# A change to a kernel

A Trainium2 kernel in raw Bass. Each change is traced through the code before it is run; then its result is given, and at the end why.

## The inputs

From the reference program:

~~~python
D_MODEL = 1024
BATCH = 1
SEQ = 256
DEPTH = 2
GRID_W = 64
HEAD_DIM = 64
N_HEADS_TOTAL = D_MODEL // HEAD_DIM
GROUP_HEADS = N_HEADS_TOTAL // 4
GROUP_KV_HEADS = GROUP_HEADS // 2
GQA_GROUP = GROUP_HEADS // GROUP_KV_HEADS
MIX_WIDTH = 4 * GROUP_HEADS * HEAD_DIM
ROPE_THETA = 10000.0
NORM_EPS = 1e-6
Q_BLOCK = 128
NEG_INF = -1e30
NA_WIN_ROWS = 8
NA_WIN_COLS = 16
MLA_Q_RANK = D_MODEL // 4
MLA_KV_RANK = D_MODEL // 8
MLA_NOPE = HEAD_DIM
MLA_ROPE = HEAD_DIM // 2
MLA_V = HEAD_DIM
SW_WINDOW = 128
D_FF = 2816
CONV_W = 3
SPLIT_SIZES = (
    GROUP_HEADS * HEAD_DIM, GROUP_HEADS * HEAD_DIM, GROUP_HEADS * HEAD_DIM,
    MLA_Q_RANK, MLA_KV_RANK, MLA_ROPE,
    GROUP_HEADS * HEAD_DIM, GROUP_KV_HEADS * HEAD_DIM, GROUP_KV_HEADS * HEAD_DIM,
    GROUP_HEADS * HEAD_DIM, GROUP_KV_HEADS * HEAD_DIM, GROUP_KV_HEADS * HEAD_DIM,
)
IN_COLS = sum(SPLIT_SIZES)
HEAD_DIM_2 = D_MODEL // 16
SB_HEADS = 6
ML_HEADS = 6
SG_GROUPS = 4
IN_WIDTH = sum(IN_SIZES)
def setup_inputs(seed=0):
    out = dict(first_inputs(seed))
    for name, value in second_inputs(seed + 1).items():
        if name != "x":
            out[name + "_2"] = value
    return out
def setup_inputs(seed=0):
    import zlib
    import numpy as np
    out = dict(_drawn_inputs(seed))
    spreads = {}
    factors = {'mla_q_gain': 2.866,
     'ax_q_gain': 3.139,
     'ax_k_gain': 3.065,
     'sw_sink': 8.0,
     'conv_b': 4.167,
     'norm1_g_2': 4.338,
     'sb_qn_g_2': 8.0,
     'sb_kn_g_2': 8.0,
     'ml_conv_b_2': 8.0,
     'ml_i_b_2': 64.0,
     'sg_vn_g_2': 8.0,
     'sg_b_2': 8.0,
     'out_g_2': 5.346,
     'norm2_g_2': 8.0}
    for name, (base, spread) in spreads.items():
        noise = np.random.default_rng([zlib.crc32(name.encode()), seed]).standard_normal(out[name].shape)
        drawn = base * np.exp(spread * noise) if base else spread * noise
        out[name] = jnp.asarray(drawn.astype(out[name].dtype))
    for name, factor in factors.items():
        out[name] = (out[name] * factor).astype(out[name].dtype)
    return out
~~~

## The kernel

This version passes the check below. Parts that the changes do not touch are left out, as marked.

~~~python
from collections import namedtuple
from contextlib import ExitStack
import numpy as np
import concourse.bass as bass
from concourse import mybir
F32 = mybir.dt.float32
F32R = mybir.dt.float32r
BF16 = mybir.dt.bfloat16
U32 = mybir.dt.uint32
ALU = mybir.AluOpType
ACT = mybir.ActivationFunctionType
AX = mybir.AxisListType.X
P = 128
T = 256
NT = T // P
D = 1024
# ... lines 17 to 28 left out
NF = FF // P
# ... lines 30 to 52 left out
def build(nc, a, out, dbg=None, blocks=(1, 2)):
    with ExitStack() as ctx:
        sb = lambda name, shape, dt=F32: ctx.enter_context(nc.sbuf_tensor(name, shape, dt))
        X = sb("X", [P, NT, D])
        CON = sb("CON", [P, NCONST])
        ZERO = sb("ZERO", [P, 512], BF16)
# ... lines 59 to 64 left out
        ARENA = sb("ARENA", [P, ARENA_N + 2 * KD * T])
        part_tensors = {}
        bank = [ctx.enter_context(nc.psum_tensor(f"bank{i}", [P, 512], F32)) for i in range(8)]
# ... lines 68 to 71 left out
        def S(name):
            if name not in semaphores:
                semaphores[name] = nc.alloc_semaphore(name)
                numbers_used.add(semaphores[name].num)
            return semaphores[name]
# ... lines 77 to 93 left out
        def shaped(at, *shape):
            n = int(np.prod(shape))
            ap = arena(at, n)
            strides = [int(np.prod(shape[i + 1:])) for i in range(len(shape))]
            return view(ap, *zip(strides, shape))
# ... lines 99 to 111 left out
        def pool_rstd(pool, ss, scale, n):
            nc.gpsimd.tensor_scalar(ss, ss, scale, EPS, ALU.mult, ALU.add)
# ... lines 114 to 117 left out
        def norm_to_ht(tag, l, which, xn_at, junk_at, extra_loads=None, raw=None):
            xn = shaped(xn_at, NT, D)
            junk = shaped(junk_at, NT, D)
            ss = STAT[:, 0:NT]
            def gain(k):
                return GAINS[:, which, l, k:k + 1]
            with nc.Block() as b:
# ... lines 125 to 129 left out
                def _(act):
                    for t in range(NT):
                        nc.scalar.activation(junk[:, t, :], X[:, t, :], ACT.Square,
                                             accum_out=ss[:, t:t + 1]).then_inc(S(tag + "_squares"), 1)
                    for k in range(KD):
                        act.wait_ge(S(tag + "_turned"), k + 1)
                        if raw is not None and k % 2 == 0:
                            nc.scalar.mul(raw[:, k, :], bank[k][:, 0:T], gain(k))
                        nc.scalar.mul(HT_HI[:, k, :], bank[k][:, 0:T], gain(k)).then_inc(S(tag + "_hi"), 1)
# ... lines 139 to 144 left out
                def _(dve):
                    for t in range(NT):
                        dve.wait_ge(S(tag + "_rstd"), t + 1)
                        nc.vector.tensor_scalar(xn[:, t, :], X[:, t, :], ss[:, t:t + 1], None, ALU.mult
                                                ).then_inc(S(tag + "_xn"), 1)
                    for k in range(KD):
                        dve.wait_ge(S(tag + "_hi"), k + 1)
                        if raw is not None and k % 2 == 1:
                            nc.vector.tensor_scalar(raw[:, k, :], bank[k][:, 0:T], gain(k), None, ALU.mult)
                        nc.vector.scalar_tensor_tensor(HT_LO[:, k, :], bank[k][:, 0:T], gain(k), HT_HI[:, k, :],
                                                       ALU.mult, ALU.subtract)
                @b.tensor
                def _(pe):
                    turn_all(pe, tag, xn)
# ... lines 159 to 205 left out
                        linear_load(sp, tag, w_view, raw_at, chunks, q)
                @b.scalar
                def _(act):
                    for n in range(n_units):
                        c, k = n // KD, n % KD
                        if k % 2 == 0:
                            act.wait_ge(S(f"{tag}_w_loaded{n // 2 % PIECES}"), 16 * (n // 2 // PIECES + 1))
                        if n >= UNITS:
                            act.wait_ge(S(tag + "_used"), n - UNITS + 1)
                        nc.scalar.copy(unit(n)[0], raw(n)).then_inc(S(tag + "_hi"), 1)
                        if k == 3 and c >= 1:
                            empty(act, nc.scalar.copy, "act", c - 1)
                    empty(act, nc.scalar.copy, "act", len(chunks) - 1)
                @b.vector
                def _(dve):
                    for n in range(n_units):
                        c, k = n // KD, n % KD
                        dve.wait_ge(S(tag + "_hi"), n + 1)
                        nc.vector.tensor_tensor(unit(n)[1], raw(n), unit(n)[0], ALU.subtract
                                                ).then_inc(S(tag + "_lo"), 1)
                        if k == 3 and c >= 1:
                            empty(dve, nc.vector.tensor_copy, "dve", c - 1)
                    empty(dve, nc.vector.tensor_copy, "dve", len(chunks) - 1)
                    if extra_dve:
                        extra_dve(dve)
                @b.tensor
                def _(pe):
                    for n in range(n_units):
                        c, k = n // KD, n % KD
                        kind, n0, w, d0 = chunks[c]
                        pe.wait_ge(S(tag + "_lo"), n + 1)
                        hi, lo = unit(n)
                        for m, (cc, i) in enumerate(fills):
                            if cc != c:
                                continue
                            if k == 0 and m >= 8:
                                pe.wait_ge(S(f"{tag}_taken_{('act', 'dve')[m % 2]}"), (m - 8) // 2 + 1)
                            tok = slice(i * P, (i + 1) * P)
                            if kind == "rows":
                                last = mm3(bank[m % 8][:, 0:w], HT_HI[:, k, tok], HT_LO[:, k, tok], hi, lo,
                                           k == 0, k == KD - 1)
                            else:
                                last = mm3(bank[m % 8][:, 0:T], hi[:, tok], lo[:, tok], HT_HI[:, k, :],
                                           HT_LO[:, k, :], k == 0, k == KD - 1)
                        last.then_inc(S(tag + "_used"), 1)
        def add_normed(tag, m, gain, gain_sem, junk, last_x_store=None):
            ss = STAT[:, 0:NT]
            with nc.Block() as b:
                @b.scalar
                def _(act):
                    for t in range(NT):
                        nc.scalar.activation(junk[:, t, :], m[:, t, :], ACT.Square,
                                             accum_out=ss[:, t:t + 1]).then_inc(S(tag + "_squares"), 1)
                @b.gpsimd
                def _(pool):
                    pool.wait_ge(S(tag + "_squares"), NT)
                    pool_rstd(pool, ss, 1.0 / D, NT).then_inc(S(tag + "_rstd"), 1)
                @b.vector
                def _(dve):
                    dve.wait_ge(S(tag + "_rstd"), 1)
                    dve.wait_ge(S(gain_sem), 16)
                    for t in range(NT):
                        nc.vector.scalar_tensor_tensor(m[:, t, :], m[:, t, :], ss[:, t:t + 1], gain,
                                                       ALU.mult, ALU.mult)
                    dve.drain()
                    nc.vector.tensor_tensor(X[:, :, :], X[:, :, :], m[:, :, :], ALU.add)
        def rope(dve, x1, x2, y1, y2, cos, sin, t1, t2):
            tt = nc.vector.tensor_tensor
            dve.drain()
            tt(t1, x1, cos, ALU.mult)
            tt(t2, x2, sin, ALU.mult)
            dve.drain()
            tt(y1, t1, t2, ALU.subtract)
            dve.drain()
            tt(t1, x2, cos, ALU.mult)
            tt(t2, x1, sin, ALU.mult)
            dve.drain()
# ... lines 283 to 289 stand in the diff
                for t in range(NT):
# ... lines 291 to 297 stand in the diff
                    pool.wait_ge(S(tag + "_squares"), 2 * t + 2)
                    nc.gpsimd.tensor_scalar(rstd[:, t:t + 1], ss[:, 2 * t:2 * t + 1], ss[:, 2 * t + 1:2 * t + 2], EPS,
                                            ALU.add, ALU.add)
                    pool.drain()
                    nc.gpsimd.tensor_tensor(rstd[:, t:t + 1], rstd[:, t:t + 1], HALF[:, 0:1], ALU.pow
                                            ).then_inc(S(tag + "_rstd"), 1)
            def dve(dve):
                dve.wait_ge(*done)
                dve.wait_ge(S(gain_sem), 16)
                for t in range(NT):
                    for n in (1, 0):
                        if n == 0:
                            dve.wait_ge(S(tag + "_squares"), 2 * t + 1)
                        cols = slice(n * 512, (n + 1) * 512)
                        nc.vector.tensor_tensor(mg[:, t, cols], out_bank[t][n][:, :], gain[:, cols], ALU.mult
                                                ).then_inc(S(tag + "_scaled"), 1)
                dve.drain()
                for t in range(NT):
                    dve.wait_ge(S(tag + "_rstd"), t + 1)
                    nc.vector.scalar_tensor_tensor(X[:, t, :], mg[:, t, :], rstd[:, t:t + 1], X[:, t, :],
                                                   ALU.mult, ALU.add).then_inc(S(tag + "_x"), 1)
            def banks_read(pe):
                pe.wait_ge(S(tag + "_squares"), 2 * NT)
                pe.wait_ge(S(tag + "_scaled"), 2 * NT)
            return stage(act=act, pool=pool, dve=dve, banks_read=banks_read)
        def pre_norm(tag, x_ready, l, which, xn, banks_read=None):
            ss = STAT[:, 120:122]
            def gain(k):
                return GAINS[:, which, l, k:k + 1]
            def act_squares(act):
                for t in range(NT):
                    act.wait_ge(*x_ready(t))
                    nc.scalar.activation(xn[:, t, :], X[:, t, :], ACT.Square, scale=D ** -0.5,
                                         accum_out=ss[:, t:t + 1]).then_inc(S(tag + "_squares"), 1)
            def act_high(act):
                for k in range(KD):
                    act.wait_ge(S(tag + "_turned"), k + 1)
                    nc.scalar.mul(HT_HI[:, k, :], bank[(k + 4) % 8][:, 0:T], gain(k)).then_inc(S(tag + "_hi"), 1)
            def pool(pool):
                for t in range(NT):
                    pool.wait_ge(S(tag + "_squares"), t + 1)
                    nc.gpsimd.tensor_scalar(ss[:, t:t + 1], ss[:, t:t + 1], EPS, None, ALU.add)
                    pool.drain()
                    nc.gpsimd.tensor_tensor(ss[:, t:t + 1], ss[:, t:t + 1], HALF[:, 0:1], ALU.pow
                                            ).then_inc(S(tag + "_rstd"), 1)
            def dve_scale(dve):
                for t in range(NT):
                    dve.wait_ge(S(tag + "_rstd"), t + 1)
                    nc.vector.tensor_scalar(xn[:, t, :], X[:, t, :], ss[:, t:t + 1], None, ALU.mult
                                            ).then_inc(S(tag + "_xn"), 1)
            def dve_low(dve):
                for k in range(KD):
                    dve.wait_ge(S(tag + "_hi"), k + 1)
                    nc.vector.scalar_tensor_tensor(HT_LO[:, k, :], bank[(k + 4) % 8][:, 0:T], gain(k), HT_HI[:, k, :],
                                                   ALU.mult, ALU.subtract).then_inc(S(tag + "_lo"), 1)
            def pe(pe):
                for t in range(NT):
                    pe.wait_ge(S(tag + "_xn"), t + 1)
                    for k in range(KD):
                        if banks_read and t == 0 and k == 4:
                            banks_read(pe)
                        last = nc.tensor.transpose(bank[(k + 4) % 8][:, t * P:(t + 1) * P],
                                                   xn[:, t, k * P:(k + 1) * P], ident)
                        if t == NT - 1:
                            last.then_inc(S(tag + "_turned"), 1)
            return stage(act_squares=act_squares, act_high=act_high, pool=pool, dve_scale=dve_scale, dve_low=dve_low,
                         pe=pe, ready=tag + "_lo")
        def row_linear(tag, w_view, raw_at, unit_at, chunks, first_bank, ring, x_low=None, dst_of=None):
            n_units = KD * len(chunks)
            fills = [(c, t) for c in range(len(chunks)) for t in range(NT)]
            def width(n):
                return chunks[n // KD][1]
            def unit(n):
                u = parts(unit_at + (n % UNITS) * UNIT_N, UNIT_N)
                return u[:, 0:width(n)], u[:, 512:512 + width(n)]
            def raw(n):
                return arena(raw_at + (n // 2 % PIECES) * PIECE_N + (n % 2) * 512, width(n))
            def out_bank(m):
# ... lines 376 to 385 left out
            def empty(eng, copy, who, c):
# ... lines 387 to 390 left out
                copy(dst_of(fills[m][1], *chunks[c]), out_bank(m)[:, 0:chunks[c][1]]
# ... lines 392 to 415 left out
            def pe(pe):
                for n in range(n_units):
# ... lines 418 to 422 left out
                    for m, (cc, t) in enumerate(fills):
# ... lines 424 to 428 left out
                        last = mm3(out_bank(m)[:, 0:width(n)], HT_HI[:, k, tok], HT_LO[:, k, tok], hi, lo,
                                   k == 0, k == KD - 1)
                    last.then_inc(S(tag + "_used"), 1)
            return stage(load=load, act=act, dve=dve, pe=pe, n_units=n_units, pieces=n_units // 2,
                         out_bank=[[out_bank(2 * c + t) for c in range(len(chunks))] for t in range(NT)],
                         done=(S(tag + "_used"), n_units), raw_free=(S(tag + "_lo"), n_units))
        def gated_ffn(tag, l, at, x_low):
# ... lines 436 to 473 left out
            def pe(pe):
# ... lines 475 to 497 left out
                for y in range(4):
                    nc.tensor.matmul(bank[y][:, :], ZERO[:, 0:P], ZERO[:, :], start=True, stop=False,
# ... lines 500 to 523 left out
            def act(act, fill):
                def take_u(s, j, j0):
# ... lines 526 to 528 left out
                    for side in range(2):
                        w1 = conv[:, j0, 4 * side + 1:4 * side + 2]
                        b1 = conv[:, j0, 4 * side + 3:4 * side + 4]
                        last = nc.scalar.activation(cc[s][:, side, :], bank[4 + s][:, side * T:(side + 1) * T],
                                                    ACT.Identity, bias=b1, scale=w1)
# ... lines 534 to 571 left out
                dve_split_up(dve, 0, 1)
                dve_split_up(dve, 1, 2)
                dve_split_down(dve, 0, 1)
            def dve(dve, fill):
                def convolve(s, j, j0):
                    dve.wait_ge(s_("ubank_free"), j + 2)
                    for tap, to, frm in ((0, slice(1, T), slice(0, T - 1)), (2, slice(0, T - 1), slice(1, T))):
                        for side in range(2):
                            u, c = us[s][:, side, :], cc[s][:, side, :]
                            w = conv[:, j0, 4 * side + tap:4 * side + tap + 1]
                            last = nc.vector.scalar_tensor_tensor(c[:, to], u[:, frm], w, c[:, to],
                                                                  ALU.mult, ALU.add)
                        if tap == 0:
                            dve.drain()
                    last.then_inc(s_("conv_ready"), 1)
                def gated(s, j):
                    dve.wait_ge(s_("gelu_ready"), j)
                    nc.vector.tensor_tensor(ge[s], ge[s], cc[s][:, 1, :], ALU.mult)
                    dve.drain()
                    dve.wait_ge(s_("down_used"), j)
                    nc.vector.tensor_copy(g_hi[s], ge[s])
                    dve.drain()
                    nc.vector.tensor_tensor(g_lo[s], ge[s], g_hi[s], ALU.subtract).then_inc(s_("g_ready"), 1)
                    dve.drain()
                    dve.sem_inc(s_("us_free"), 1)
                dve.wait_ge(s_("conv_loaded"), 16)
                with dve.Fori(0, NF // 2 - 1) as it:
                    for s in range(2):
                        convolve(s, it * 2 + (s + 1), it * 2 + s)
                        dve_split_up(dve, s, it * 2 + (s + 3))
                        gated(s, it * 2 + (s + 1))
                        dve_split_down(dve, 1 - s, it * 2 + (s + 2))
                convolve(0, NF - 1, NF - 2)
                gated(0, NF - 1)
                dve_split_down(dve, 1, NF)
                fill(dve, 0, 4)
                convolve(1, NF, NF - 1)
                gated(1, NF)
                fill(dve, 4, 8)
            return stage(sp_early=sp_early, sp_rest=sp_rest, pe_early=pe_early, pe=pe, act_early=act_early, act=act,
                         dve_early=dve_early, dve=dve, out_bank=[[bank[2 * t + n] for n in range(2)] for t in range(NT)],
                         done=(s_("down_used"), NF + 2))
        def first_layers():
            RING_AT, UNIT_AT = 0, PIECES * PIECE_N
            MIX_AT = UNIT_AT + UNITS * UNIT_N
            at = MIX_AT
            def take(n):
                nonlocal at
                at += n
                assert at <= EXTRA_AT, at
                return at - n
            z = shaped(take(NT * IN1), NT, IN1)
            bias_at = take(4 * NT * T)
            bias = shaped(bias_at, 4, NT, T)
            rot_c = shaped(take(NT * 6 * HD), NT, 6 * HD)
            rot_d = shaped(take(NT * 6 * HD), NT, 6 * HD)
            lat = shaped(take(NT * 384), NT, 384)
            latT = shaped(take(3 * T), 3, T)
            qb = shaped(take(NT * 384), NT, 384)
            kvb = shaped(take(NT * 512), NT, 512)
            kb = shaped(take(NT * 384), NT, 384)
            qkT_at = take(18 * T)
            qk_hi = view(parts(qkT_at, 18 * T), (T, 18), (1, T))
            qk_lo = view(parts(UNIT_AT, 18 * T), (T, 18), (1, T))
            mixed_at = take(NT * D)
            gains_at = take(8 + 4 + 384 + 4)
            w_uq = shaped(take(2 * 384), 2, 384)
            w_ukv = arena(take(512), 512)
            c_in_at = take(3 * NT * T)
            s_sb = shaped(c_in_at, 3, NT, T)
            p_sb = shaped(mixed_at, 3, NT, T)
            pT = shaped(take(2 * 2 * T), 2, 2, T)
            post_gain_at = take(2 * D)
            xn = shaped(take(NT * D), NT, D)
            mla_gain = arena(gains_at + 8, 3)
            ax_gain = arena(gains_at + 12, 384)
            sink = arena(gains_at + 396, 4)
# ... lines 649 to 655 stand in the diff
                                                                 for l in range(L)]
            lasting_numbers = [S(name).num for name in lasting]
            def clear_passing():
                nums = sorted(numbers_used.difference(lasting_numbers))
                assert nums == list(range(nums[0], nums[-1] + 1)), nums
                nc.all_engine_barrier(sems_to_clear=range(nums[0], nums[-1] + 1))
            in_linear, out_linear, ring = [], [], [0] * PIECES
            for l in range(L):
                in_linear.append(row_linear("in1", a["w_in"][l].rearrange("(k p) n -> p k n", p=P), RING_AT, UNIT_AT,
                                            in_chunks, 4, ring, x_low="pre_lo",
                                            dst_of=lambda t, n0, w: z[:, t, n0:n0 + w]))
                ring = [ring[q] + len(range(q, in_linear[l].pieces, PIECES)) for q in range(PIECES)]
                out_linear.append(row_linear("out1", a["w_out"][l].rearrange("(k p) n -> p k n", p=P), RING_AT, UNIT_AT,
                                             out_chunks, 0, ring))
                ring = [ring[q] + len(range(q, out_linear[l].pieces, PIECES)) for q in range(PIECES)]
            ffn = [gated_ffn("ffn", l, FFN_AT, "mid_lo") for l in range(L)]
            def load_params(sp, l):
                sp.dma_start(mla_gain, a["mla_gain"][l, :, :]).then_inc(S("prep_params"), 16)
                sp.dma_start(ax_gain, a["ax_gain"][l:l + 1, :].broadcast_to([P, 384])).then_inc(S("prep_params"), 16)
                sp.dma_start(w_uq, a["mla_w_uq"][l].rearrange("(k p) n -> p k n", p=P)).then_inc(S("prep_params"), 16)
                sp.dma_start(w_ukv, a["mla_w_ukv"][l, :, :]).then_inc(S("prep_params"), 16)
                sp.dma_start(sink, a["sw_sink"][l:l + 1, :].broadcast_to([P, 4])).then_inc(S("sink_loaded"), 16)
                sp.dma_start(mix_post, a["mix_post_gain"][l:l + 1, :].broadcast_to([P, D])
                             ).then_inc(S(f"mix_post_{l}"), 16)
                sp.dma_start(ffn_post, a["ffn_post_gain"][l:l + 1, :].broadcast_to([P, D])
                             ).then_inc(S(f"ffn_post_{l}"), 16)
                sp.dma_start(arena(bias_at, 4 * NT * T), a["rpb_rows"][l, :, :]).then_inc(S("rpb_loaded"), 16)
            def nothing(eng, n0, n1):
                pass
            def mix(l):
                ssB = STAT[:, 0:4]
                ssC = view(STAT[:, 16:28], (6, NT), (1, 6))
                sq = shaped(mixed_at, NT, 6 * HD)
                c_in = shaped(c_in_at, NT, 6 * HD)
                t1_at = mixed_at + 768
                t2_at = t1_at + 400
                groups = []
                for g in range(2):
                    groups.append((lambda t, g=g: z[:, t, A_Q + g * P:A_Q + (g + 1) * P], P))
                for g in range(2):
                    groups.append((lambda t, g=g: z[:, t, A_K + g * P:A_K + (g + 1) * P], P))
                for rot in (rot_d, rot_c):
                    for g in range(3):
                        groups.append((lambda t, g=g, rot=rot: rot[:, t, g * P:(g + 1) * P], P))
                for h in range(4):
                    groups.append((lambda t, h=h: qb[:, t, h * 96:(h + 1) * 96], 96))
                for h in range(4):
                    groups.append((lambda t, h=h: kb[:, t, h * 96:(h + 1) * 96], 96))
                READY = [0] * 4 + [1] * 3 + [2] * 3 + [3] * 8
                with nc.Block() as b:
                    @b.sync
                    def _(sp):
                        out_linear[l].load(sp, 0, PIECES)
                    @b.scalar
                    def _(act):
                        junk = shaped(mixed_at + 1600, 256)
                        for t in range(NT):
                            nc.scalar.activation(junk, z[:, t, B_CQ:B_CQ + 256], ACT.Square,
                                                 accum_out=ssB[:, t:t + 1])
                            act.drain()
                            nc.scalar.activation(junk[:, 0:128], z[:, t, B_CKV:B_CKV + 128], ACT.Square,
                                                 accum_out=ssB[:, 2 + t:3 + t])
                            act.drain()
                        act.sem_inc(S("lat_squares"), 1)
                        act.wait_ge(S("prep_params"), 64)
                        for i in range(3):
                            act.wait_ge(S("lat_turned"), i + 1)
                            nc.scalar.mul(latT[:, i, :], bank[i][:, 0:T], mla_gain[:, i:i + 1]
                                          ).then_inc(S("latT_ready"), 1)
                        for t in range(NT):
                            act.wait_ge(S("lat_up"), 2 * t + 1)
                            nc.scalar.copy(qb[:, t, :], bank[4 + t][:, 0:384])
                            act.wait_ge(S("lat_up"), 2 * t + 2)
                            nc.scalar.copy(kvb[:, t, :], bank[6 + t][:, :]).then_inc(S("up_ready"), 1)
                        for g, (_, n) in enumerate(groups):
                            act.wait_ge(S("qk_turned"), g + 1)
                            nc.scalar.copy(qk_hi[0:n, g, :], bank[g % 4][0:n, 0:T]).then_inc(S("qk_hi"), 1)
# ... lines 733 to 856 left out
                with nc.Block() as b:
# ... lines 858 to 905 left out
                            if kind in ("na", "sw"):
                                add = bias[:, i, :, :] if kind == "na" else const("mask_sw", (T, NT), (1, T))
                                nc.vector.scalar_tensor_tensor(s, frm, sc, add, ALU.mult, ALU.add
                                                               ).then_inc(S("att_scaled"), 1)
                            else:
                                nc.vector.tensor_scalar(s, frm, sc, None, ALU.mult).then_inc(S("att_scaled"), 1)
                            dve.drain()
                            last = nc.vector.tensor_reduce(nmax[:, h, :], s, AX, ALU.max, negate=True)
                            if kind == "sw":
                                dve.drain()
                                last = nc.vector.tensor_scalar(nmax[:, h, :], nmax[:, h, :], nsink[:, i:i + 1], None,
                                                               ALU.min)
                            last.then_inc(S("att_max"), 1)
                        def normalised(h):
                            kind, i = heads[h][0], heads[h][6]
                            dve.wait_ge(S("att_exp"), h + 1)
                            if kind == "sw":
                                nc.vector.tensor_tensor(sums[:, h, :], sums[:, h, :], sinke[:, i, :], ALU.add)
                                dve.drain()
                            nc.vector.reciprocal(sums[:, h, :], sums[:, h, :]).then_inc(S("att_recip"), 1)
                            dve.drain()
                            nc.vector.tensor_scalar(p_sb[:, h % 3, 0, :], p_sb[:, h % 3, 0, :], sums[:, h, 0:1], None,
                                                    ALU.mult).then_inc(S("att_probs"), 1)
                        def low_part(pair):
                            dve.wait_ge(S("att_hi"), pair + 1)
                            nc.vector.tensor_tensor(HT_LO[:, pair, :], bank[4 + pair % 2][:, 0:T], HT_HI[:, pair, :],
                                                    ALU.subtract).then_inc(S("att_lo"), 1)
                        dve.wait_ge(S("sink_loaded"), 16)
                        nc.vector.tensor_scalar(nsink, sink, -1.0, None, ALU.mult)
                        for h in range(3):
                            scaled(h)
                        normalised(0)
                        for h in range(NHD):
                            if h + 1 < NHD:
                                normalised(h + 1)
                            if h + 3 < NHD:
                                scaled(h + 3)
                            if h >= 2 and h % 2 == 0:
                                low_part(h // 2 - 1)
                        low_part(NHD // 2 - 1)
                    @b.gpsimd
                    def _(pool):
                        for h in range(NHD):
                            pool.wait_ge(S("att_recip"), h + 1)
                            nc.gpsimd.tensor_scalar(p_sb[:, h % 3, 1, :], p_sb[:, h % 3, 1, :], sums[:, h, 1:2], None,
                                                    ALU.mult).then_inc(S("att_probs_pool"), 1)
                    @b.scalar
                    def _(act):
                        def exps(h):
                            kind, i = heads[h][0], heads[h][6]
                            act.wait_ge(S("att_max"), h + 1)
                            if h >= 3:
                                act.wait_ge(S("att_turned"), h - 2)
                            if kind == "sw":
                                nc.scalar.activation(sinke[:, i, :], nmax[:, h, :], ACT.Exp, bias=sink[:, i:i + 1])
                            for t in range(NT):
                                last = nc.scalar.activation(p_sb[:, h % 3, t, :], s_sb[:, h % 3, t, :], ACT.Exp,
                                                            bias=nmax[:, h, t:t + 1], accum_out=sums[:, h, t:t + 1])
                            last.then_inc(S("att_exp"), 1)
                        def out_turned(h):
                            act.wait_ge(S("att_turned"), h + 1)
                            if h >= 2:
                                act.wait_ge(S("att_values"), h - 1)
                            nc.scalar.copy(pT[:, h % 2, :, :], view(bank[2 + h % 2][:, :], (T, 2), (1, T))
                                           ).then_inc(S("att_probsT"), 1)
                        def high_part(pair):
                            act.wait_ge(S("att_values"), 2 * pair + 2)
                            nc.scalar.copy(HT_HI[:, pair, :], bank[4 + pair % 2][:, 0:T]).then_inc(S("att_hi"), 1)
                        exps(0)
                        exps(1)
                        for h in range(NHD):
                            out_turned(h)
                            if h >= 2 and h % 2 == 0:
                                high_part(h // 2 - 1)
                            if h + 2 < NHD:
                                exps(h + 2)
# ... lines 982 to 991 stand in the diff
                                   after_ffn.banks_read)
                with nc.Block() as b:
                    @b.sync
                    def _(sp):
                        up_down.sp_early(sp)
                        sp.wait_ge(*out.raw_free)
                        if l + 1 < L:
                            following.load(sp, 0, PIECES)
                        up_down.sp_rest(sp)
                        if l + 1 < L:
                            sp.wait_ge(S("after_ffn_scaled"), 2 * NT)
                            following.load(sp, PIECES, PIECES + 4)
                            load_params(sp, l + 1)
                            following.load(sp, PIECES + 4, following.pieces)
                    @b.gpsimd
                    def _(pool):
                        after_mix.pool(pool)
                        mid.pool(pool)
                        after_ffn.pool(pool)
                        if l + 1 < L:
                            pre.pool(pool)
                    @b.scalar
                    def _(act):
                        out.act(act, 0, out.n_units)
                        up_down.act_early(act)
                        after_mix.act(act)
                        mid.act_squares(act)
                        mid.act_high(act)
                        up_down.act(act, following.act if l + 1 < L else nothing)
                        after_ffn.act(act)
                        if l + 1 < L:
                            pre.act_squares(act)
                            pre.act_high(act)
                            following.act(act, 8, following.n_units)
                    @b.vector
                    def _(dve):
                        out.dve(dve, 0, out.n_units)
                        up_down.dve_early(dve)
                        after_mix.dve(dve)
                        mid.dve_scale(dve)
                        mid.dve_low(dve)
                        up_down.dve(dve, following.dve if l + 1 < L else nothing)
                        after_ffn.dve(dve)
                        if l + 1 < L:
                            pre.dve_scale(dve)
                            pre.dve_low(dve)
                            following.dve(dve, 8, following.n_units)
                    @b.tensor
# ... lines 1040 to 1048 stand in the diff
            pre = pre_norm("pre", lambda t: (S(f"x_loaded{t}"), 16), 0, 0, xn)
            with nc.Block() as b:
                @b.sync
                def _(sp):
                    for t in range(NT):
                        sp.dma_start(X[:, t, :], a["x"][0, t * P:(t + 1) * P, :]).then_inc(S(f"x_loaded{t}"), 16)
                    sp.dma_start(CON[:, :], a["consts"][:, :]).then_inc(S("consts_loaded"), 16)
                    sp.dma_start(GAINS[:, :, :, :], a["norm_gains"]).then_inc(S("gains_loaded"), 16)
                    first.load(sp, 0, PIECES)
                    sp.dma_start(ARENA[:, EXTRA_AT:EXTRA_AT + NCONST1], a["consts1"][:, :]
                                 ).then_inc(S("consts1_loaded"), 16)
                    load_params(sp, 0)
                    first.load(sp, PIECES, first.pieces)
                @b.gpsimd
                def _(pool):
                    nc.gpsimd.memset(HALF[:, :], -0.5)
                    pool.drain()
                    pre.pool(pool)
                @b.scalar
                def _(act):
                    pre.act_squares(act)
                    first.act(act, 0, 6)
                    act.wait_ge(S("gains_loaded"), 16)
                    pre.act_high(act)
                    first.act(act, 6, first.n_units)
                @b.vector
                def _(dve):
                    nc.vector.memset(ZERO[:, :], 0.0)
                    pre.dve_scale(dve)
                    first.dve(dve, 0, 6)
                    dve.wait_ge(S("gains_loaded"), 16)
                    pre.dve_low(dve)
                    first.dve(dve, 6, first.n_units)
                @b.tensor
                def _(pe):
                    pe.wait_ge(S("consts_loaded"), 16)
                    pre.pe(pe)
                    first.pe(pe)
            for l in range(L):
                mix(l)
                clear_passing()
                feed_forward(l)
        def second_layer(l):
            at = 0
            def take(n):
                nonlocal at
                at += n
                assert at <= EXTRA_AT, at
                return at - n
            z = shaped(take(NT * Z2), NT, Z2)
            RING_AT = take(PIECES * PIECE_N)
            UNIT_AT = take(UNITS * UNIT_N)
            qkc_at = take(6 * T)
            qkc = shaped(qkc_at, 6, T)
            qkm = shaped(take(6 * T), 6, T)
            sb_hi = view(parts(take(6 * T), 6 * T), (T, 6), (1, T))
            sb_lo = view(parts(qkc_at, 6 * T), (T, 6), (1, T))
            sq_at = take(NT * D)
            ycat = shaped(take(NT * D), NT, D)
            xn_at = take(4096)
            sgm = shaped(xn_at + NT * D, 6, T)
            work_at = xn_at
            vaug = shaped(take(NT * NH6 * 65), NT, NH6, 65)
            sgw = shaped(take(SGG * P), SGG, P)
            uv = shaped(take(NT * 512), NT, 512)
            og = shaped(take(NT * 384), NT, 384)
            sbg = arena(take(768), 768)
            svg = arena(take(256), 256)
            conv = shaped(take(32), 6, 5)
            ifb = arena(take(2), 2)
            sgb = arena(take(4), 4)
            row_at = take(8 * T)
            def row(i):
                return ARENA[0:NH6, row_at + i * T:row_at + (i + 1) * T]
            w_in = a["w_in_2"][l].rearrange("(k p) n -> p k n", p=P)
            w_out = a["w_out_2"][l].rearrange("(k p) n -> p k n", p=P)
            in_chunks = [("rows", 0, 512, 0), ("rows", 512, 512, 512), ("rows", 1024, 128, 1024),
# ... lines 1126 to 1153 left out
            with nc.Block() as b:
# ... lines 1155 to 1159 left out
                def _(act):
# ... lines 1161 to 1166 left out
                    nc.scalar.activation(row(2), row(2), ACT.Exp, scale=-1.0)
# ... lines 1168 to 1172 left out
                    nc.scalar.activation(row(6), row(6), ACT.Exp, scale=-1.0).then_inc(S("em_ready"), 1)
# ... lines 1174 to 1278 left out
            with nc.Block() as b:
# ... lines 1280 to 1419 left out
                def _(act):
                    def ml_weight(h):
# ... lines 1422 to 1424 left out
                        nc.scalar.activation(ml_wt[h % 2], ml_arg[h % 2], ACT.Exp, scale=-1.0
                                             ).then_inc(S("ml_weight"), 1)
                    for h in range(NH6):
# ... lines 1428 to 1430 left out
                        nc.scalar.activation(lg[h], lg[h], ACT.Exp, scale=-1.0)
# ... lines 1432 to 1436 left out
                    for h in range(NH6):
# ... lines 1438 to 1440 left out
                        nc.scalar.activation(sb_wt[h % 2], lg[h], ACT.Exp, scale=-1.0).then_inc(S("sb_weight"), 1)
# ... lines 1442 to 1445 left out
            with nc.Block() as b:
                def gain(k):
                    return GAINS[:, 4, l, k:k + 1]
                @b.scalar
                def _(act):
                    for t in range(NT):
                        nc.scalar.activation(sq16[:, t, :], ycat[:, t, :], ACT.Square).then_inc(S("y_squares"), 1)
                    for k in range(KD):
                        act.wait_ge(S("y_turned"), k + 1)
                        nc.scalar.mul(HT_HI[:, k, :], bank[k][:, 0:T], gain(k)).then_inc(S("y_hi"), 1)
                @b.vector
                def _(dve):
# ... lines 1458 to 1469 left out
                    for k in range(KD):
                        dve.wait_ge(S("y_hi"), k + 1)
                        nc.vector.scalar_tensor_tensor(HT_LO[:, k, :], bank[k][:, 0:T], gain(k), HT_HI[:, k, :],
# ... lines 1473 to 1491 left out
        def peer(l):
# ... lines 1493 to 1530 left out
            xn = shaped(xn_at, NT, D)
# ... lines 1532 to 1540 left out
            junk = shaped(5 * 2 * D, NT, D)
# ... lines 1542 to 1555 left out
            def run():
                with nc.Block() as b:
# ... lines 1558 to 1580 left out
                    def _(pe):
                        turn_all(pe, "peer", xn)
# ... lines 1583 to 1631 left out
                    def _(act):
# ... lines 1633 to 1651 left out
                        for t in range(NT):
                            nc.scalar.activation(junk[:, t, :], X[:, t, :], ACT.Square,
# ... lines 1654 to 1675 left out
                    def _(dve):
# ... lines 1677 to 1737 left out
                        def quad_dots(q):
                            for i in range(q * QUAD, (q + 1) * QUAD):
# ... lines 1740 to 1742 left out
                                last = v.tensor_tensor_reduce(u, u, xn[:, t, :], 1.0, 0.0, ALU.mult, ALU.add,
# ... lines 1744 to 1761 left out
                        for t in range(NT):
                            dve.wait_ge(S("peer_rstd"), t + 1)
                            v.scalar_tensor_tensor(xn[:, t, :], X[:, t, :], ss[:, t:t + 1], gain_row,
# ... lines 1765 to 1820 left out
    before = tok[:, :, None] < keys
# ... lines 1822 to 1888 left out
~~~

## The check

Each version is built for the chip and then run in the instruction-level simulator with its race detector on. The run must end, and the outputs must be finite and agree with the reference within bounds. A version can fail by a data race, a semaphore race, a deadlock, NaN or inf, wrong values, a read of memory that it has not written, or a refusal by the build. The simulator fills memory that was never written with NaN and refuses most reads of bytes that still belong to an earlier tile.

## Change 1, to the kernel above

~~~diff
--- before.py
+++ after.py
@@ -283,7 +283,10 @@
             return tt(y2, t1, t2, ALU.add)
         def stage(**programs):
             return namedtuple("Stage", programs)(**programs)
-        def post_norm(tag, done, out_bank, gain, gain_sem, mg, junk_bank):
+        def keep_busy(count):
+            for _ in range(count):
+                nc.tensor.matmul(bank[7][:, :], ZERO[:, 0:P], ZERO[:, :], start=True, stop=True)
+        def post_norm(tag, done, out_bank, gain, gain_sem, mg, junk):
             ss, rstd = STAT[:, 112:116], STAT[:, 116:118]
             def act(act):
                 act.wait_ge(*done)
@@ -291,7 +294,7 @@
                     for n in range(2):
                         if n == 1:
                             act.wait_ge(S(tag + "_scaled"), 2 * t + 1)
-                        nc.scalar.activation(junk_bank[t][n][:, :], out_bank[t][n][:, :], ACT.Square, scale=D ** -0.5,
+                        nc.scalar.activation(junk[:, 2 * t + n, :], out_bank[t][n][:, :], ACT.Square, scale=D ** -0.5,
                                              accum_out=ss[:, 2 * t + n:2 * t + n + 1]).then_inc(S(tag + "_squares"), 1)
             def pool(pool):
                 for t in range(NT):
@@ -649,7 +652,7 @@
             mix_post = arena(post_gain_at, D)
             ffn_post = arena(post_gain_at + D, D)
             FFN_AT = MIX_AT
-            junk_bank = [[bank[4 + 2 * t + n] for n in range(2)] for t in range(NT)]
+            junk = shaped(FFN_AT + 18432, 2 * NT, 512)
             in_chunks = [(n, min(512, IN1 - n)) for n in range(0, IN1, 512)]
             out_chunks = [(n, 512) for n in range(0, D, 512)]
             lasting = ["consts1_loaded"] + [f"w_loaded{q}" for q in range(PIECES)] + [f"{gain}_{l}" for gain in ("mix_post", "ffn_post")
@@ -982,10 +985,10 @@
                         high_part(NHD // 2 - 1)
             def feed_forward(l):
                 out, up_down = out_linear[l], ffn[l]
-                after_mix = post_norm("after_mix", out.done, out.out_bank, mix_post, f"mix_post_{l}", xn, junk_bank)
+                after_mix = post_norm("after_mix", out.done, out.out_bank, mix_post, f"mix_post_{l}", xn, junk)
                 mid = pre_norm("mid", lambda t: (S("after_mix_x"), t + 1), l, 1, xn, after_mix.banks_read)
                 after_ffn = post_norm("after_ffn", up_down.done, up_down.out_bank, ffn_post, f"ffn_post_{l}",
-                                      xn, junk_bank)
+                                      xn, junk)
                 if l + 1 < L:
                     following = in_linear[l + 1]
                     pre = pre_norm("pre", lambda t: (S("after_ffn_x"), t + 1), l + 1, 0, xn,
@@ -1040,9 +1043,11 @@
                     def _(pe):
                         up_down.pe_early(pe)
                         out.pe(pe)
+                        keep_busy(32)
                         mid.pe(pe)
                         up_down.pe(pe)
                         if l + 1 < L:
+                            keep_busy(32)
                             pre.pe(pe)
                             following.pe(pe)
             first = in_linear[0]
~~~

### Trace

1. The diff, hunk by hunk.
   - Hunk 1 adds `keep_busy(count)`: PE matmuls of `ZERO` (bf16) into `bank[7]`, with start and stop set and no increment. It also renames the last argument of `post_norm` to `junk`.
   - Hunk 2: the ACT Square output moves from PSUM `junk_bank[t][n]` to `junk[:, 2 * t + n, :]`. The semaphores `_squares` and `_scaled` are unchanged.
   - Hunk 3: `junk = shaped(FFN_AT + 18432, 2 * NT, 512)`, which is 4 × 512 = 2048 fp32 words of ARENA.
   - Hunk 4 passes `junk` to `after_mix` and `after_ffn`.
   - Hunk 5: `keep_busy(32)` goes between `out.pe` and `mid.pe`, and between `up_down.pe` and `pre.pe` when `l + 1 < L`.

2. Legality of the new operands. `ZERO[:, 0:P]` is [128,128] bf16 and `ZERO[:, :]` is [128,512] bf16. The output is 512 fp32, one bank. The same two operands already appear in `nc.tensor.matmul(bank[y][:, :], ZERO[:, 0:P], ZERO[:, :], ...)`. `ZERO` is written by DVE's `memset` in the first block, while both calls sit in the later feed-forward blocks, past `clear_passing()` and its all-engine barrier. An ACT output in SBUF is legal. This closes.

3. Does the first `keep_busy` collide on bank 7? `out` has `first_bank` 0 and two chunks by two tiles, so it makes 4 fills, m = 0..3. The old `junk_bank` took banks 4..7 beside them. `out_bank`'s body is left out, but those facts put `out` in banks 0..3. ACT no longer writes bank 7 here. The attention readers belong to an earlier block, ahead of the barrier in `clear_passing()`. `mid.pe` writes bank 7 next (k = 3) on the same engine, and the Trainium skill's tensor-engine page says matmuls start and complete in program order. No printed reader is in flight.

4. Does the second `keep_busy` collide? Bank 7 was last read by `mid.act_high` and `mid.dve_low` at k = 3. `dve_low` waits for `_hi` >= 4 there and then increments `mid_lo`. The up projections in `up_down.pe` contract over all eight k of `HT_LO`, and `gated_ffn` receives `"mid_lo"` as `x_low`. Its wait lines are left out, but it cannot read all of `HT_LO` properly before all eight increments. The printed FFN banks are 0..3 and `bank[4 + s]`, so 4 and 5. `following.act` and `following.dve` run only units 0..7 in the fills, chunk c = 0, so `empty` (c >= 1 at k == 3) reads no bank. `after_ffn` reads banks 0..3. Bank 7 is free.

5. Which bytes does `junk` cover? Offsets in words from MIX_AT = FFN_AT. The `IN1` line is left out. The input split sums to 768 + 416 + 512 + 512 = 2208, and `rot_c` and `rot_d` show that both later groups are in `z`, so IN1 = 2208.
   - z 0..4416; bias (2048) to 6464; rot_c to 7232; rot_d to 8000; lat to 8768; latT to 9536.
   - qb to 10304; kvb to 11328; kb to 12096; qkT (4608) to 16704; mixed 16704..18752.
   - gains (400) 18752..19152; w_uq (768) 19152..19920; w_ukv (512) 19920..20432.
   - c_in 20432..21968; pT to 22992; post gains 22992..25040; xn 25040..27088.

   `junk` is 18432..20480. It covers the tail of `mixed`, all of the gains with `sink`, `w_uq`, `w_ukv`, and 48 words of `c_in`. It touches neither xn nor the post gains. The four slices are J0 18432..18944, J1 18944..19456, J2 19456..19968 and J3 19968..20480.

6. Does `after_mix` damage live parameters? Layer l's gains, `w_uq`, `w_ukv` and `sink` are read in `mix(l)`, before the barrier. The squares come later. Overlap with FFN buffers cannot be judged because that layout is left out.

7. Who else writes those bytes in the feed-forward block for l = 0? SP does: `sp.wait_ge(S("after_ffn_scaled"), 2 * NT)`, then `following.load(sp, PIECES, PIECES + 4)`, then `load_params(sp, l + 1)`. The last one stores into `mla_gain`, `ax_gain`, `w_uq`, `w_ukv` and `sink`. Are all four `after_ffn` squares complete at scaled = 4? By hand:
   - ACT t=0 n=0: no scaled wait, writes J0, squares 1.
   - DVE t=0 n=1: scaled 1. DVE t=0 n=0: waits squares >= 1, scaled 2.
   - ACT t=0 n=1: waits scaled >= 1, writes J1, squares 2.
   - ACT t=1 n=0: writes J2, squares 3.
   - DVE t=1 n=1: scaled 3. DVE t=1 n=0: waits squares >= 3, scaled 4.
   - ACT t=1 n=1: waits scaled >= 3, writes J3, squares 4.

   Scaled = 4 therefore implies squares 3, not 4. J0, J1 and J2 are ordered before SP. J3 is not: ACT's last square and DVE's last scaling can run side by side.

8. Does J3 meet a DMA target? J3 is 19968..20480 and `w_ukv` is 19920..20432, so they share 464 words per partition. A small change in IN1 would not part them, as a shift of several hundred words is needed. The previous version kept these squares in PSUM, so SP's wait on `scaled` had to cover the gain and the banks, but not these squares.

9. Could the intervening `following.load` order SP behind ACT? Its body is left out. Pieces PIECES..PIECES+3 reuse the slots of units 0..7, and `raw_free` shows raw slots are released by DVE's `_lo`. Those eight units are split in `fill(dve, 0, 4)` and `fill(dve, 4, 8)`, ahead of `after_ffn.dve`, and their ACT halves precede `after_ffn.act`. Such waits say nothing about the fourth square. Waits on later units would come after `pre`, which is not needed for four pieces. Nor do DMAs order against ACT by themselves. The suspicion stands.

10. Remaining places. `_squares` and `_scaled` counts are unchanged at 4 each per tag. `banks_read` still covers banks 0..3, and SP needs no new increment, so no deadlock arises. The sums go to `ss` through `accum_out`, so the junk values themselves are never used. On a likely schedule the square ends before `w_ukv` lands, so wrong values would be second to the race report.

11. Forecast: the PE additions are ordered. The first fault is an unordered write pair at l = 0: ACT's fourth `after_ffn` square into J3 against SP's DMA into `w_ukv`. No printed wait joins them on any schedule, so the race detector should report a data race.

Verdict before the run: it fails with a data race (chance of passing: 10 in 100).

### Result

The version failed with a data race.

~~~text
RaceCondition: Single-core race (core 0)
WRITE(ARENA) without proper synchronization with prior op WRITE(ARENA) which is Activation instruction #406, but this WRITE is only synchronized with Activation instructions through #405. The current op is SDMA packets on HWDGE queue of SP (qSPDynamicHW) engines 0,1,2,3,4,5,6,7,8,9,10,11,12,13,14,15 (#101 on engine 0).
Prior Instruction I-2074 : ACT Activation wait:S[after_ffn_scaled]>=3 out=[dt.float32@ARENA_set+36352:[[49920, 128], [1, 512]], dt.float32@STAT_set+115:[[192, 128], [1, 1]]] in=[dt.float32@bank3_set:[[512, 128], [1, 512]], 0, 0.03125, 0] func=ActivationFunctionType.Square  update:S[after_ffn_squares]++1
Current Instruction I-1757 :  SP DMACopy out=[dt.float32@ARENA_set+36304:[[49920, 128], [1, 512]]] in=[dt.float32@in_mla_w_ukv_set+65536:[[512, 128], [1, 512]]] queue=qSPDynamicHW mode=Copy oob_is_err=True cce_op=AluOpType.bypass single_packet=False ant_dge_precooked=True  update:S[prep_params]+=16
~~~

## Trying a fix

Steps 7 and 8 found it. I-2074 is the fourth `after_ffn` square, writing J3 at ARENA+36352. I-1757 is SP's `w_ukv` DMA at ARENA+36304; 464 words overlap. `scaled` at 4 covers ACT only through #405; SP must wait for the fourth square.

~~~diff
--- before.py
+++ after.py
@@ -1005,4 +1005,5 @@
                             sp.wait_ge(S("after_ffn_scaled"), 2 * NT)
                             following.load(sp, PIECES, PIECES + 4)
+                            sp.wait_ge(S("after_ffn_squares"), 2 * NT)
                             load_params(sp, l + 1)
                             following.load(sp, PIECES + 4, following.pieces)
~~~

The count of `after_ffn_squares` reaches 2 * NT only when J3 is written, so every parameter DMA follows all four squares; the `scaled` wait stays for the gain reads. No square needs anything SP issues after the new wait, so no deadlock is expected, and the barrier keeps the clear behind it. An overlap of `junk` with an unprinted FFN buffer could still surface, but the run had already reached the last `after_ffn` square, which makes that unlikely. Chance of passing: 91 in 100.

The patched version passed the check.

The pass confirms that SP's wait on the fourth square's own increment is enough in the simulator; the patched version was not run on a chip. It cures the fault and keeps the whole change. It gives up the overlap of that square with all of `load_params(sp, l + 1)`, though only the `w_ukv` store met it; a wait just before that store would hold back less, but `load_params(sp, 0)` shares the line. That no square needs later SP work rests partly on left-out bodies.

## Why change 1 failed

The deciding rule comes from the code's waits and the message: a wait on DVE's count covers only those ACT squares that DVE itself waited for, and DVE's fourth scaling waits for three. Before the change the throwaway output went to PSUM, which the parameter DMAs do not touch.

The Trainium skill's architecture page calls unsynchronised access to the same memory a real hazard. On a chip a square that writes after the DMA has landed would overwrite 464 of the 512 words of layer 1's `w_ukv` in each partition; no run here shows how often.

The trace in hindsight. Steps 7 and 8 decided it, and both hold in what the forecast used: three squares covered, and the overlap of J3 with `w_ukv`. The distance between the two starts in the message is the 48 words of step 5's layout, so the assumed IN1 = 2208 fits. One clause of step 8 is false, without effect on the forecast: SP's wait never had to cover the banks, since SP issues only DMAs there and a DMA cannot touch PSUM.

Step 4 rested on left-out lines: the FFN's waits on `mid_lo`, and the condition on `following`'s calls of `empty`. Step 9 rested on the unseen `load` body; the message settles that it adds no wait on the fourth square. Step 6 left the overlap of `junk` with FFN buffers open, and step 3 took `out`'s banks without `out_bank`'s body. The patched version, with the same `junk` and `keep_busy` calls, passes in the simulator, so neither brought a fault there. Step 10's likely schedule was not run to its end.

To carry over. When a scratch output moves from PSUM into an SBUF arena, list every other access to those bytes, DMAs included, and check that each is ordered against the scratch writes. A later access needs a wait, an explicit drain or a barrier that covers the last scratch write; the wait can be, for example, on its own increment or on a counter whose engine waited for that write; a counter that can run one step ahead does not do.
